# Two mixed-attention MLP layers, then a modulated recurrent and grid-attention block

A Trainium2 kernel in Tile, and a series of changes to it. Each change is traced through the code, then its result is given.

The kernel runs two layers of gated linear attention, sparse softmax attention and spatial gating, each followed by a gated MLP, then a modulated block with a bidirectional scan and grid attention. Float32 operands are split into a rounded F32R part and a remainder, and TensorE forms three products in one of eight PSUM banks of `ps`. ScalarE and VectorE evacuate the banks into the `SLOTS` tiles of `big`, while weights stream through `wraw` and `whl`. Python generators, stepped in the order of `WEAVE` and `WEAVE2`, fix the order in which the code writes its tiles. The framework derives the semaphores from tile accesses and gives each tile its slot at its first write.

## The inputs

The reference program's inputs, by name, type and shape:

~~~text
x: float32 [1, 512, 1024]
attn_norm: float32 [2, 1024]
w_in: float32 [2, 1024, 2600]
cmp_pos_k: float32 [2, 32, 64]
cmp_w1_k: float32 [2, 2048, 256]
cmp_w2_k: float32 [2, 256, 64]
cmp_pos_v: float32 [2, 32, 64]
cmp_w1_v: float32 [2, 2048, 256]
cmp_w2_v: float32 [2, 256, 64]
gla_w_up: float32 [2, 16, 128]
gla_b_up: float32 [2, 128]
gla_norm: float32 [2, 64]
sg_ln_g: float32 [2, 256]
sg_ln_b: float32 [2, 256]
sg_w: float32 [2, 4, 128, 128]
sg_b: float32 [2, 4, 128]
w_out: float32 [2, 1024, 1024]
ffn_norm: float32 [2, 1024]
w_gate: float32 [2, 1024, 2816]
w_up: float32 [2, 1024, 2816]
w_down: float32 [2, 2816, 1024]
final_norm: float32 [1024]
c_2: float32 [1, 1024]
g_pre_2: float32 [1, 1024]
w_c_2: float32 [1, 1024, 3072]
b_c_2: float32 [1, 3072]
w_in_2: float32 [1, 1024, 8192]
conv_w_2: float32 [1, 4, 1024]
conv_b_2: float32 [1, 1024]
w_r_f_2: float32 [1, 16, 64, 64]
b_r_f_2: float32 [1, 1024]
w_i_f_2: float32 [1, 16, 64, 64]
b_i_f_2: float32 [1, 1024]
lam_f_2: float32 [1, 1024]
w_r_b_2: float32 [1, 16, 64, 64]
b_r_b_2: float32 [1, 1024]
w_i_b_2: float32 [1, 16, 64, 64]
b_i_b_2: float32 [1, 1024]
lam_b_2: float32 [1, 1024]
rpb_2: float32 [1, 16, 15, 31]
w_pa_2: float32 [1, 1024, 1024]
w_pb_2: float32 [1, 1024, 1024]
w_o_2: float32 [1, 1024, 1024]
g_final_2: float32 [1024]
~~~

## The kernel

This version passes the check below. Parts that the changes do not touch are left out, as marked.

~~~python
import math
from contextlib import ExitStack
import numpy as np
import concourse.bass as bass
from concourse import mybir
F32 = mybir.dt.float32
F32R = mybir.dt.float32r
I32 = mybir.dt.int32
AF = mybir.ActivationFunctionType
ALU = mybir.AluOpType
AX = mybir.AxisListType.X
PSUM = bass.MemoryType.PSUM
P = 128
S = 512
D = 1024
KT = D // P
NT = S // P
DFF = 2816
FT = DFF // P
LAYERS = 2
EPS = 1e-6
NEG = -1e30
GELU_C = math.sqrt(2.0 / math.pi)
LEVELS = (32, 16, 8, 4, 2, 1)
NAW = ((8, 32, 0), (0, 32, 8), (0, 32, 24), (0, 24, 40))
SLOTS = 74
M2_K = {0: 3, 3: 3, 6: 2}
WEAVE = "kgcgqgqgqkgqgcgaqvkaqqvgvgvcggskgrgramgscaagaamaaaaaaaaaasagaa"
WEAVE2 = "pprnprrnrpnrnprpnrrrpnnprrrnprnnrpnprnrnprrnprrrwnpnrprnpnrnrpwrwnrwpnnwrwnwwwn"
AHEAD = 2
def body(tc, a, out):
    nc = tc.nc
    V, A, G, T = nc.vector, nc.scalar, nc.gpsimd, nc.tensor
    dma = nc.sync.dma_start
    dmag = nc.gpsimd.dma_start
    def mm(o, l, r, st=True, sp=True):
        T.matmul(o, l, r, start=st, stop=sp)
    ctx = ExitStack()
    def pool(name, bufs=1, space=None, stack=None):
        kw = {"space": space} if space is not None else {}
        return (stack or ctx).enter_context(tc.tile_pool(name=name, bufs=bufs, **kw))
    const = pool("const")
    small = pool("small", 2)
    big = pool("big", SLOTS)
    wraw = pool("wraw", 3)
    whl = pool("whl", 3)
    ps = pool("ps", 8, PSUM)
    dram = pool("dram", 1, bass.MemoryType.DRAM)
    xdram = dram.tile([P, KT, S], F32, tag="xspill", name="xspill")
    def bank():
        return ps.tile([P, S], F32, tag="bank", name="bank")
    def slot(dt=F32, shape=(P, S)):
        return big.tile(list(shape), dt, tag="b", name="b")
    def wtile(shape, tag, dt=F32, bufs=None, pl=None):
        kw = {} if bufs is None else {"bufs": bufs}
        return (pl or small).tile(list(shape), dt, tag=tag, name=tag, **kw)
    half = [slice(64 * g, 64 * g + 64) for g in range(2)]
    def tsl(t):
        return slice(t * P, (t + 1) * P)
    turn = [0, 0]
    def fetch(src, n):
        raw = wraw.tile([P, 1024], F32, tag="raw", name="raw")
        dma(raw[:, :n], src)
        return raw
    def halves(raw, nk, width):
        n = nk * width
        hi = whl.tile([P, 1024], F32R, tag="whi", name="whi")
        A.activation(hi[:, :n], raw[:, :n], AF.Copy)
        lo = whl.tile([P, 1024], F32R, tag="wlo", name="wlo")
        turn[0] += 1
        (G if turn[1] and turn[0] % turn[1] == 0 else V).tensor_tensor(lo[:, :n], raw[:, :n], hi[:, :n].bitcast(F32), op=ALU.subtract)
        return (hi[:, :n].rearrange("p (k c) -> p k c", c=width),
                lo[:, :n].rearrange("p (k c) -> p k c", c=width))
    def stream(src, nk, width):
        return halves(fetch(src, nk * width), nk, width)
    def three(o, wh, wl, xh, xl, st, sp):
        mm(o, wh, xh, st, False)
        mm(o, wh, xl, False, False)
        mm(o, wl, xh, False, sp)
    def gemm(src, act, between=None):
        o = bank()
        n = len(act)
        for c0 in range(0, n, 8):
            m = min(8, n - c0)
            wh, wl = stream(src[:, c0 * P:(c0 + m) * P], m, P)
            for i in range(m):
                k = c0 + i
                three(o[:], wh[:, i], wl[:, i], act[k][0][:], act[k][1][:], k == 0, k == n - 1)
                if between and k == n * 5 // 8:
                    between()
        return o
    def gemm_halves(src, act, done):
        po = [bank(), bank()]
        n = len(act)
        ws = [stream(src[:, c0 * P:min(c0 + 8, n) * P], min(8, n - c0), P) for c0 in range(0, n, 8)]
        for e, o in enumerate(po):
            cols = slice(256 * e, 256 * e + 256)
            for k in range(n):
                wh, wl = ws[k // 8]
                three(o[:, :256], wh[:, k % 8], wl[:, k % 8], act[k][0][:, cols], act[k][1][:, cols], k == 0, k == n - 1)
                if e and k == n * 5 // 8:
                    done(0, po[0])
        done(1, po[1])
    def gemm_late(srcs, act, order=tuple(range(KT)), late=1):
        po = [bank() for _ in srcs]
        ws = []
        for o, src in zip(po, srcs):
            wh, wl = stream(src, KT, P)
            ws.append((wh, wl))
            for k in order[:KT - late]:
                three(o[:], wh[:, k], wl[:, k], act[k][0][:], act[k][1][:], k == order[0], False)
        for k in order[KT - late:]:
            for o, (wh, wl) in zip(po, ws):
                three(o[:], wh[:, k], wl[:, k], act[k][0][:], act[k][1][:], False, k == order[-1])
        return po
    def gemm_tok_halves(chunks, act, width):
        po = [bank() for _ in range(NT)]
        for c0 in range(0, len(chunks), 2):
            ws = [stream(src, kn, width) for src, kn in chunks[c0:c0 + 2]]
            for e in range(2):
                k = sum(kn for _, kn in chunks[:c0])
                for (_, kn), (wh, wl) in zip(chunks[c0:c0 + 2], ws):
                    for i in range(kn):
                        for t in (2 * e, 2 * e + 1):
                            three(po[t][:, :width], act[k][0][:, tsl(t)], act[k][1][:, tsl(t)], wh[:, i], wl[:, i], k == 0, k == KT - 1)
                        k += 1
        return po
    def gemm_tok(chunks, act, width, raws=None):
        po = [bank() for _ in range(NT)]
        k = 0
        for n, (src, kn) in enumerate(chunks):
            wh, wl = halves(raws[n], kn, width) if raws else stream(src, kn, width)
            for i in range(kn):
                for t in range(NT):
                    three(po[t][:, :width], act[k][0][:, tsl(t)], act[k][1][:, tsl(t)], wh[:, i], wl[:, i], k == 0, k == KT - 1)
                k += 1
        return po
    def cload(name, shape, dt=F32, src=None):
        t = const.tile(list(shape), dt, tag=name, name=name)
        dma(t[:], a[name] if src is None else src)
        return t
# ... lines 142 to 150 left out
    ones = const.tile([P, 1], F32, tag="ones", name="ones")
    V.memset(ones[:], 1.0)
    half_ = const.tile([P, 16], F32, tag="half", name="half")
    V.memset(half_[:], 0.5)
    mhalf = const.tile([P, 16], F32, tag="mhalf", name="mhalf")
    V.memset(mhalf[:], -0.5)
    fing = const.tile([P, KT], F32, tag="fing", name="fing")
# ... lines 158 to 160 left out
    tiny = const.tile([P, 1], F32, tag="tiny", name="tiny")
    V.memset(tiny[:], 1e-34)
    class Sumsq:
        def __init__(self, eng=G):
            self.acc, self.last, self.bank, self.eng = None, None, None, eng
        def add(self, src, scale=1.0):
            sq = slot()
            A.activation(sq[:], src, AF.Square, scale=scale)
            if self.acc is None:
                self.acc = sq
            elif self.last is None or self.bank:
                self.last = sq
            else:
                self.eng.tensor_tensor(self.acc[:], self.acc[:], self.last[:], op=ALU.add)
                self.last = sq
        def begin(self):
            self.eng.tensor_tensor(self.acc[:], self.acc[:], self.last[:], op=ALU.add)
            self.bank, self.last = bank(), None
            for t in range(NT):
                mm(self.bank[:, t:t + 1], self.acc[:, tsl(t)], ones[:], t == 0, False)
        def sums(self):
            if self.bank:
                for t in range(NT):
                    mm(self.bank[:, t:t + 1], self.last[:, tsl(t)], ones[:], False, t == NT - 1)
                return self.bank
            p = bank()
            for t in range(NT):
                mm(p[:, t:t + 1], self.acc[:, tsl(t)], ones[:], True, False)
                mm(p[:, t:t + 1], self.last[:, tsl(t)], ones[:], False, True)
            return p
    def tok_stat(acc, n):
        p = acc.sums()
        m = small.tile([P, NT], F32, tag="m_st", name="m_st")
        V.tensor_scalar(m[:], p[:, :NT], 1.0 / n, EPS, op0=ALU.mult, op1=ALU.add)
        return m
    def rsqrt(m, w):
        r = small.tile([P, 16], F32, tag="rs", name="rs")
        G.tensor_tensor(r[:, :w], m, mhalf[:, :w], op=ALU.pow)
        return r
    def bcast(r, copied=True):
        p = bank()
        for t in range(NT):
            mm(p[:, tsl(t)], r[:, t:t + 1].to_broadcast([P, P]), ident[:])
        if not copied:
            return p
        b = slot()
        A.activation(b[:], p[:], AF.Copy)
        return b
    def pair():
        return slot(F32R), slot(F32R)
    def feed(src, gcol):
        h, l_ = pair()
        A.activation(h[:], src, AF.Copy, scale=gcol)
        V.scalar_tensor_tensor(l_[:], src, gcol, h[:].bitcast(F32), op0=ALU.mult, op1=ALU.subtract)
        return h, l_
    def split(src, hi, lo, scale=1.0):
        A.activation(hi, src, AF.Copy, scale=scale)
        if scale == 1.0:
            V.tensor_tensor(lo, src, hi.bitcast(F32), op=ALU.subtract)
        else:
            V.scalar_tensor_tensor(lo, src, scale, hi.bitcast(F32), op0=ALU.mult, op1=ALU.subtract)
    def gelu2(dst, src, w, t1, t2):
        A.activation(t1[:, :w], src, AF.Square, scale=math.sqrt(0.044715))
        V.scalar_tensor_tensor(t1[:, :w], t1[:, :w], 1.0, src, op0=ALU.add, op1=ALU.mult)
        A.activation(t2[:, :w], t1[:, :w], AF.Tanh, scale=GELU_C)
        V.scalar_tensor_tensor(dst, t2[:, :w], 1.0, src, op0=ALU.add, op1=ALU.mult)
# ... lines 227 to 229 left out
    def second_constants():
        nonlocal c2, mod, nsp, nsp2, hb, sc_
        c2 = cload("c2", [P, 16, KT])
        mod = const.tile([P, 3, KT], F32, tag="mod", name="mod")
        sc_ = const.tile([P, KT], F32, tag="silc", name="silc")
# ... lines 235 to 237 left out
        nsp = const.tile([P, 2, KT], F32, tag="nsp", name="nsp")
        tl = const.tile([P, 2, KT], F32, tag="tl", name="tl")
# ... lines 240 to 245 left out
        nsp2 = const.tile([P, 2, KT], F32, tag="nsp2", name="nsp2")
        V.tensor_scalar(nsp2[:], nsp[:], 2.0, None, op0=ALU.mult)
        hb = const.tile([P, 4, KT], F32, tag="hb", name="hb")
        V.tensor_scalar(hb[:], c2[:, 9:13], 0.5, None, op0=ALU.mult)
    def modulation():
        for n in range(3):
            ma = [slot(), slot()]
            for k in range(KT):
                raw = wraw.tile([P, 1024], F32, tag="raw", name="raw")
# ... lines 255 to 268 left out
    for l in range(LAYERS):
# ... lines 270 to 281 left out
        V.memset(kcb[:], 0.0)
        vc = wtile([P, P], "vc", pl=lp)
        cm = wtile([P, NT, 32], "cm", pl=lp)
        bs = wtile([P, 2, P], "sgbs", pl=lp)
        fold = wtile([P, 64], "fold", pl=lp)
        for e in range(2):
            G.tensor_copy(fold[half[e]], ident[half[e], half[e]])
        wi = a["w_in_t"][l]
        def proj(i):
            return gemm(wi[i], act)
        po = gemm_tok([(a["w_in_m2"][l][:, k0 * 296:(k0 + kn) * 296], kn) for k0, kn in M2_K.items()], act, 296,
                      raws if l == 0 else None)
        if l == 0:
            for j in range(KT):
# ... lines 296 to 304 left out
        for t in range(NT):
            V.tensor_scalar(ga[:, t], po[t][:, 256:296], rs[:, t:t + 1], None, op0=ALU.mult)
            A.activation(sv[t // 2][:, t % 2], po[t][:, :256], AF.Copy, scale=rs[:, t:t + 1])
        A.activation(gate[:], ga[:, :, :24], AF.Tanh, scale=0.5)
        V.tensor_scalar(gate[:], gate[:], 0.5, 0.5, op0=ALU.mult, op1=ALU.add)
        vT = [slot(shape=(P, 2, 2, P)) for _ in range(2)]
        gv = [slot(shape=(P, 2, 256)) for _ in range(2)]
        ogla = [pair(), pair()]
        osg = [pair(), pair()]
        onsa = []
        trig = [slot(), slot()]
        amask = slot()
        kd = [None] * 4
        qn = [None] * 4
        kl = [None] * 4
        qs = [None] * 8
        def values():
            po = [bank() for _ in range(NT)]
            for kk in range(4):
                wh, wl = stream(a["w_in_m1"][l, kk], 2, 512)
                for k in (2 * kk, 2 * kk + 1):
                    for t in range(NT):
                        three(po[t][:], act[k][0][:, tsl(t)], act[k][1][:, tsl(t)], wh[:, k % 2], wl[:, k % 2], k == 0, k == KT - 1)
                if kk < 3:
                    yield
            for t in range(NT):
                A.activation(vT[t // 2][:, t % 2].rearrange("p a b -> p (a b)"), po[t][:, :256], AF.Copy, scale=rs[:, t:t + 1])
                A.activation(gv[t // 2][:, t % 2], po[t][:, 256:], AF.Copy, scale=rs[:, t:t + 1])
            yield
        def gla():
# ... lines 335 to 347 left out
            V.tensor_scalar(mn[:], pz[:], gw[:, 128:129], 0.0, op0=ALU.add, op1=ALU.min)
            V.tensor_tensor(mn[:], mn[:], ab[:], op=ALU.subtract)
            b = slot()
            for c in range(8):
                cs = slice(64 * c, 64 * c + 64)
                V.tensor_tensor_scan(b[:, cs], ones[:].to_broadcast([P, 64]), mn[:, cs], 0.0, op0=ALU.mult, op1=ALU.add)
            yield
# ... lines 355 to 371 left out
            def gram(h, kk, qq, n):
                p = bank()
                hr = slice(32 * h, 32 * h + 32)
                for t in range(NT):
                    for s4 in range(n):
                        o0 = 32 * s4 * (4 // n)
                        c0 = t * P + o0
                        q0 = c0 if n == 4 else c0 + 32
                        mm(p[o0:o0 + 32, t * 32:t * 32 + 32], kk[hr, c0:c0 + 32], qq[hr, q0:q0 + 32])
                return p[:, :P].rearrange("p (t i) -> p t i", t=NT)
            def level(s_):
# ... lines 383 to 385 left out
                X = slot()
# ... lines 387 to 399 left out
            for li, s_ in enumerate(LEVELS):
                X = Xs[li]
# ... lines 402 to 465 left out
            mg = small.tile([P, 16], F32, tag="gm", name="gm")
# ... lines 467 to 482 left out
        def gla_gate():
            for hp in range(2):
                p = proj(10 + hp)
                r1 = slot()
                V.tensor_tensor(r1[:], p[:], rb[:], op=ALU.mult)
                t1 = slot()
                A.activation(t1[:], r1[:], AF.Tanh, scale=0.5)
                V.scalar_tensor_tensor(r1[:], t1[:], 1.0, r1[:], op0=ALU.add, op1=ALU.mult)
                gr.append(r1)
                yield
        def compress(which):
# ... lines 494 to 511 left out
            yield
            ph = bank()
            for i in range(16):
                mm(ph[half[i % 2], :256], blk[i // 8][:, i % 8].rearrange("p g c -> p (g c)"), w1[i // 2][:, i % 2], i < 2, i > 13)
            hs2 = wtile([P, 256], "c_hs2", pl=lp, bufs=2)
            A.copy(hs2[:], ph[:, :256])
            yield
            p = bank()
            for f in range(2):
                mm(p[:, half[f]], hs2[:, tsl(f)], fold[:])
            hs = wtile([P, P], "c_hs", pl=lp, bufs=2)
            A.copy(hs[:], p[:, :P])
# ... lines 524 to 531 left out
            w2 = wtile([P, 2, 256], "c_w2", pl=lp, bufs=2)
            dma(*((w2[:], a["cmp_w2k"][l]) if which == 0 else (w2[:, :, :64], a["cmp_w2v"][l])))
            yield
            if which == 0:
                pk = bank()
                for s_ in range(2):
                    for f in range(2):
                        mm(pk[:, s_ * 64:s_ * 64 + 64], w2[:, f, tsl(s_)], hid[:, f], f == 0, f == 1)
                tg = wtile([P, 2, 64], "c_tg", pl=lp)
                dma(tg[:], a["c_trigc"])
# ... lines 542 to 546 left out
                for g in range(2):
                    V.tensor_scalar(kcb[half[g], g], kcT[half[g], 32 * g:32 * g + 32], 0.0625, None, op0=ALU.mult)
            else:
                for g in range(2):
                    pv = bank()
                    for f in range(2):
                        mm(pv[:, :64], hds[g][:, f].rearrange("p a c -> p (a c)"), w2[:, f, :64], f == 0, f == 1)
                    A.activation(vc[:, half[g]], pv[:, :64], AF.Copy, scale=0.5)
            yield
        def rotary():
            for e in range(2):
                dma(trig[e][:], a["c_trig"][:, e])
            dma(amask[:], a["c_amask"])
            def finish(i, q1, q2):
                qr = slot()
                V.tensor_tensor(qr[:], q1[:], trig[0][:], op=ALU.mult)
                G.tensor_tensor(q2[:], q2[:], trig[1][:], op=ALU.mult)
                V.tensor_tensor(qr[:], qr[:], q2[:], op=ALU.add)
                if i < 4:
                    qn[i] = qr
                for g in range(2):
                    o = half[1 - g]
                    s_ = half[g]
                    t_ = slot(F32R)
                    if i < 4:
                        qs[4 * g + i] = t_
                        A.activation(t_[s_], qr[s_], AF.Copy, scale=0.125)
                        V.scalar_tensor_tensor(t_[o], qr[s_], 0.125, t_[s_].bitcast(F32), op0=ALU.mult, op1=ALU.subtract)
                    else:
                        kd[2 * (i - 4) + g] = t_
                        A.activation(t_[s_], qr[s_], AF.Copy)
                        A.activation(t_[o], qr[s_], AF.Copy)
                        l_ = slot(F32R)
                        G.memset(l_[o].bitcast(F32), 0.0)
                        V.tensor_tensor(l_[s_], qr[s_], t_[s_].bitcast(F32), op=ALU.subtract)
                        kl[2 * (i - 4) + g] = l_
            prev = None
            for i in (4, 5, 0, 1, 2, 3):
                p = proj(i)
                q1 = slot()
                V.tensor_tensor(q1[:], p[:], rb[:], op=ALU.mult)
                q2 = slot()
                for b_ in range(4):
                    dmag(q2[32 * b_:32 * b_ + 32], q1[32 * (b_ ^ 1):32 * (b_ ^ 1) + 32])
                if prev:
                    finish(*prev)
                prev = (i, q1, q2)
                yield
            finish(*prev)
            yield
        def gating():
            gb2 = slot(shape=(P, 2, 256))
            dma(gb2[:], a["sg_gb"][l].partition_broadcast(P))
            wT = slot(shape=(P, 4, P))
            dma(wT[:], a["sg_wT"][l])
            G.affine_select(wT[:], wT[:], pattern=[[0, 4], [1, P]], compare_op=ALU.is_ge, fill=0.0, base=0, channel_multiplier=-1)
            for g in range(4):
                dma(bs[half[g % 2], g // 2], a["sg_b"][l, g].partition_broadcast(64))
            mv = small.tile([P, NT, 2], F32, tag="sgmv", name="sgmv")
            for th in range(2):
                gelu2(sv[th].rearrange("p a b -> p (a b)"), sv[th].rearrange("p a b -> p (a b)"), S, slot(), slot())
            for t in range(NT):
                bst = small.tile([P, 6], F32, tag="sgst", name="sgst")
                V.bn_stats(bst[:], sv[t // 2][:, t % 2])
                V.bn_aggr(mv[:, t], bst[:])
            var = small.tile([P, NT], F32, tag="sgvar", name="sgvar")
            V.tensor_scalar(var[:], mv[:, :, 1], 4.0 * EPS, None, op0=ALU.add)
            rl = rsqrt(var[:], NT)
            for t in range(NT):
                vg = sv[t // 2][:, t % 2]
                V.tensor_scalar(vg, vg, mv[:, t, 0:1], rl[:, t:t + 1], op0=ALU.subtract, op1=ALU.mult)
                G.tensor_tensor(vg, vg, gb2[:, 0], op=ALU.mult)
                G.tensor_tensor(vg, vg, gb2[:, 1], op=ALU.add)
            us = []
            for gp_ in range(2):
                p = proj(12 + gp_)
                u = slot()
                V.tensor_tensor(u[:], p[:], rb[:], op=ALU.mult)
                gelu2(u[:], u[:], S, slot(), slot())
                us.append(u)
                yield
            for gp_ in range(2):
                u = us[gp_]
                p = bank()
                for t in range(NT):
                    for par in range(2):
                        g = 2 * gp_ + par
                        mm(p[half[par], tsl(t)], sv[t // 2][:, t % 2, 64 * g:64 * g + 64], wT[:, g])
                s1 = slot()
                V.tensor_tensor(s1.rearrange("p (t i) -> p t i", t=NT), p.rearrange("p (t i) -> p t i", t=NT),
                                bs[:, gp_, None, :].to_broadcast([P, NT, P]), op=ALU.add)
                V.tensor_tensor(s1[:], s1[:], u[:], op=ALU.mult)
                split(s1[:], osg[gp_][0][:], osg[gp_][1][:], 0.5)
            yield
        pcT = []
        def compressed():
            dma(cm[:], a["c_cmask"])
            pcs = []
            for ih in range(2):
                p = bank()
                pv = p.rearrange("p (q h c) -> p q h c", q=NT, h=4)
                for qb in range(NT):
                    for i in range(2):
                        mm(pv[:, qb, 2 * i:2 * i + 2], qn[2 * ih + i][:, tsl(qb)], kcb[:])
                pc = slot(shape=(P, NT, 4, 32))
                pcf = pc.rearrange("p q h c -> p (q h) c")
                V.tensor_tensor(pc[:], pv, cm[:, :, None, :].to_broadcast([P, NT, 4, 32]), op=ALU.add)
                mx = small.tile([P, 16], F32, tag="cmx", name="cmx")
                V.tensor_reduce(mx[:], pcf, axis=AX, op=ALU.max)
                V.tensor_scalar(mx[:], mx[:], -1e29, None, op0=ALU.max)
                V.tensor_tensor(pcf, pcf, mx[:, :, None].to_broadcast([P, 16, 32]), op=ALU.subtract)
                A.activation(pc[:], pc[:], AF.Exp)
                sm = small.tile([P, 16], F32, tag="csm", name="csm")
                V.tensor_reduce(sm[:], pcf, axis=AX, op=ALU.add)
                V.tensor_scalar(sm[:], sm[:], 1e-30, None, op0=ALU.max)
                V.reciprocal(sm[:], sm[:])
                for i in range(2):
                    sv_ = sm.rearrange("p (q i g) -> p q i g", q=NT, i=2)[:, :, i]
                    V.tensor_tensor(sv_, sv_, gate[:, :, 6 * ih + 3 * i::12], op=ALU.mult)
                G.tensor_tensor(pcf, pcf, sm[:, :, None].to_broadcast([P, 16, 32]), op=ALU.mult)
                pcs.append(pc)
            yield
            for ih in range(2):
                p = bank()
                for qb in range(NT):
                    T.transpose(p[:, tsl(qb)], pcs[ih][:, qb].rearrange("p h c -> p (h c)"), ident[:])
                t_ = slot()
                A.activation(t_[:], p[:], AF.Copy)
                pcT.append(t_)
            yield
        def soft(i, path):
            bc, sc_q1 = bank(), slot()
            ph = []
            for g in range(2):
                h = 4 * g + i
                ba, bb_ = bank(), bank()
                sa, sb = slot(), slot()
                bk = [ba[:, :128], bc[:, 256 * g:256 * g + 256], ba[:, 128:], bb_[:]]
                pg = [sa[:, :128], sc_q1[:, 256 * g:256 * g + 256], sa[:, 128:], sb[:]]
                nm = small.tile([P, NT], F32, tag="nm", name="nm", bufs=6)
                dn = small.tile([P, NT], F32, tag="dn", name="dn", bufs=6)
                for qb in (3, 0, 2, 1):
                    w = (qb + 1) * P
                    p = bk[qb]
                    mm(p, qs[h][:, tsl(qb)], kd[2 * path + g][:, :w], True, False)
                    mm(p, qs[h][:, tsl(qb)], kl[2 * path + g][:, :w], False, True)
                    V.tensor_tensor_reduce(out=pg[qb], in0=p, in1=amask[:, S - w:], op0=ALU.add, op1=ALU.min,
                                           scale=-1.0, scalar=-NEG, accum_out=nm[:, qb:qb + 1])
                for qb in (3, 0, 2, 1):
                    A.activation(pg[qb], pg[qb], AF.Exp, bias=nm[:, qb:qb + 1], scale=-1.0, accum_out=dn[:, qb:qb + 1])
                V.reciprocal(dn[:], dn[:])
                V.tensor_tensor(dn[:], dn[:], gate[:, :, h * 3 + 1 + path], op=ALU.mult)
                for qb in (3, 0, 2, 1):
                    V.tensor_scalar(pg[qb], pg[qb], dn[:, qb:qb + 1], None, op0=ALU.mult)
                ph.append(pg)
                yield ph
        def weighted(ph, path, po_):
            sT = [[None] * NT, [None] * NT]
            def tr(p, g, kb, c0):
                for qb in range(kb, NT):
                    T.transpose(p[:, c0 + (qb - kb) * P:c0 + (qb - kb + 1) * P], ph[g][qb][:, tsl(kb)], ident[:])
            def pv(kb):
                for g in range(2):
                    mm(po_[half[g], kb * P:], vT[kb // 2][:, kb % 2, path, half[g]], sT[g][kb], path == 0 and kb == 0, False)
            for g in range(2):
                p = bank()
                t_ = slot()
                tr(p, g, 0, 0)
                (V.tensor_copy if g else A.copy)(t_[:], p[:])
                sT[g][0] = t_[:]
            yield
            for g in range(2):
                p = bank()
                t_ = slot()
                tr(p, g, 1, 0)
                tr(p, g, 3, 384)
                A.copy(t_[:], p[:])
                sT[g][1], sT[g][3] = t_[:, :384], t_[:, 384:]
            p = bank()
            t_ = slot()
            for g in range(2):
                tr(p, g, 2, 256 * g)
                sT[g][2] = t_[:, 256 * g:256 * g + 256]
            A.copy(t_[:], p[:])
            yield
            for kb in (0, 1, 3, 2):
                pv(kb)
            yield
        def attend():
            seq = [(i, path) for i in range(4) for path in range(2)]
            ph = []
            done = None
            for n in range(AHEAD):
                for r_ in soft(*seq[n]):
                    yield
                ph.append(r_)
            late = None
            def heads(i, po_):
                for g in range(2):
                    rows = slice(64 * (i % 2) + 32 * g, 64 * (i % 2) + 32 * g + 32)
                    mm(po_[half[g]], vc[rows, half[g]], pcT[i // 2][rows], False, True)
                o_ = pair()
                split(po_[:], o_[0][:], o_[1][:])
                onsa.append(o_)
            def finish(w_, i, path, po_):
                next(w_)
                if path == 1:
                    heads(i, po_)
            for n, (i, path) in enumerate(seq):
                nx = soft(*seq[n + AHEAD]) if n + AHEAD < len(seq) else None
                if path == 0:
                    po_ = bank()
                w_ = weighted(ph[n], path, po_)
                if nx:
                    next(nx)
                next(w_)
                if late:
                    finish(*late)
                yield
                if nx:
                    ph.append(next(nx))
                next(w_)
                late = (w_, i, path, po_)
                yield
            finish(*late)
        tasks = {"v": values(), "g": gla(), "r": gla_gate(), "k": compress(0), "c": compress(1), "q": rotary(),
                 "s": gating(), "m": compressed(), "a": attend()}
        for c in WEAVE:
            next(tasks[c], None)
        for t in tasks.values():
            for _ in t:
                pass
        turn[1] = 0
        heads = ogla + osg + onsa
        x = [slot() for _ in range(KT)]
        for j in range(KT):
            dma(x[j][:], (a["x"] if l == 0 else xdram)[:, j])
        act = []
        acc = Sumsq()
        po = gemm_late([a["w_out"][l, j] for j in range(2)], heads, (4, 5, 6, 2, 3, 7, 0, 1), 3)
        for j in range(KT):
            p = po[j] if j < 2 else gemm(a["w_out"][l, j], heads)
            V.tensor_tensor(x[j][:], x[j][:], p[:], op=ALU.add)
            act.append(feed(x[j][:], norms[:, 2 + l, j:j + 1]))
            acc.add(x[j][:])
        st.close()
        if l == 0:
            second_constants()
        filler = modulation() if l == 0 else iter(())
        uh = []
        for f in range(FT):
# ... lines 798 to 802 left out
            elif f == 1:
                pg, pu = early
            else:
                pg = gemm(a["w_gate"][l, f], act)
                pu = gemm(a["w_up"][l, f], act)
# ... lines 808 to 814 left out
            V.scalar_tensor_tensor(u1[:], g1[:], 0.5, u1[:], op0=ALU.mult, op1=ALU.mult)
            u_ = pair()
            split(u1[:], u_[0][:], u_[1][:])
            uh.append(u_)
            next(filler, None)
            if f % 8 == 7:
                next(filler, None)
        for _ in filler:
            pass
        act = []
        acc = Sumsq()
        acc2 = Sumsq() if last else None
        for j in range(KT - 1 if last else KT):
            p = gemm(a["w_down"][l, j], uh)
            V.tensor_tensor(x[j][:], x[j][:], p[:], op=ALU.add)
# ... lines 830 to 835 left out
    hsc = small.tile([P, KT], F32, tag="hsc", name="hsc")
# ... lines 837 to 843 left out
    def modulated(e, j):
        cols = slice(256 * e, 256 * e + 256)
        t1 = slot()
        t_ = t1[:, :256]
        hi, lo = act[j][0][:, cols], act[j][1][:, cols]
        V.tensor_tensor(t_, x[j][:, cols], rb2[e][:, :256], op=ALU.mult)
        A.activation(hi, t_, AF.Identity, bias=mod[:, 0, j:j + 1], scale=hsc[:, j:j + 1])
        V.tensor_scalar(t_, t_, hsc[:, j:j + 1], mod[:, 0, j:j + 1], op0=ALU.mult, op1=ALU.add)
        V.tensor_tensor(lo, t_, hi.bitcast(F32), op=ALU.subtract)
    def normed(e, p):
# ... lines 854 to 863 left out
        m2 = small.tile([P, 2], F32, tag="m2_st", name="m2_st")
# ... lines 865 to 878 left out
    def proj2(i):
        return gemm(w2[i], act)
    def silu2(p):
        z = slot()
        A.activation(z[:], p[:], AF.Tanh, scale=0.5)
        V.scalar_tensor_tensor(z[:], z[:], 1.0, p[:], op0=ALU.add, op1=ALU.mult)
        return z
    ya = []
    def recurrent():
        for j0 in range(0, KT, 2):
# ... lines 889 to 924 left out
            for j in range(j0, j0 + 2):
                hh = []
                for d in range(2):
# ... lines 928 to 931 left out
                    h_ = slot()
                    rv = slice(None, None, -1) if d else slice(None)
                    V.tensor_tensor_scan(h_[:, rv], ae[:, rv], gi[:, rv], 0.0, op0=ALU.mult, op1=ALU.add)
                    hh.append(h_)
                V.tensor_tensor(hh[0][:], hh[0][:], hh[1][:], op=ALU.add)
                V.scalar_tensor_tensor(hh[0][:], hh[0][:], 0.5, sz[j][:], op0=ALU.mult, op1=ALU.mult)
                y_ = pair()
                split(hh[0][:], y_[0][:], y_[1][:])
                ya.append(y_)
            yield
# ... lines 942 to 944 left out
    nmask = np_.tile([P, 3, 256], F32, tag="nmask", name="nmask")
    dma(nmask[:], a["c_nmask"])
    vg = {}
    def grid_values(hv):
        vs = [[slot() for _ in range(2)] for _ in range(NT)]
        po = (gemm_tok if hv else gemm_tok_halves)([(a["w_v_2"][hv, kk], 2) for kk in range(4)], act, 512)
        for t in range(NT):
            vr = slot()
            (V.tensor_copy if t % 2 else A.copy)(vr[:], po[t][:])
            for j, (lo_, hi_, c0) in enumerate(NAW):
                n = hi_ - lo_
                for w in (2 * t, 2 * t + 1):
                    r0 = 64 * (w % 2) + c0
                    dmag(vs[j][w // 4][n * (w % 4):n * (w % 4) + n], vr[r0:r0 + n])
        vg[hv] = vs
    def grid_scores(hp, nq, nk):
        pts = []
        for e in range(2):
# ... lines 963 to 965 left out
            bm = wtile([P, 3, 256], "nbm", pl=np_, bufs=2)
            for m_, (lo_, hi_, c0) in enumerate((NAW[0], NAW[1], NAW[3])):
                n = hi_ - lo_
                G.tensor_tensor(bm[:, m_, :8 * n].rearrange("p (w c) -> p w c", c=n), bt[:, :, lo_:hi_],
                                nmask[:, m_, :8 * n].rearrange("p (w c) -> p w c", c=n), op=ALU.add)
            nm = small.tile([P, NT], F32, tag="nm", name="nm", bufs=6)
            dn = small.tile([P, NT], F32, tag="dn", name="dn", bufs=6)
            pq = [slot(shape=(P, 2, 256)) for _ in range(2)]
            bk = [bank(), bank()]
            for j, (lo_, hi_, c0) in enumerate(NAW):
                n = hi_ - lo_
                p = bk[j // 2][:, 256 * (j % 2):256 * (j % 2) + 8 * n]
                for part in range(2):
                    mm(p, nq[e][:, tsl(j)], nk[e][part].rearrange("d (r c) -> d r c", c=64)[:, :, c0:c0 + n], part == 0, part == 1)
                V.tensor_tensor_reduce(out=pq[j // 2][:, j % 2, :8 * n], in0=p, in1=bm[:, (0, 1, 1, 2)[j], :8 * n],
                                       op0=ALU.add, op1=ALU.min, scale=-1.0, scalar=-NEG, accum_out=nm[:, j:j + 1])
            for j, (lo_, hi_, c0) in enumerate(NAW):
                w = pq[j // 2][:, j % 2, :8 * (hi_ - lo_)]
                A.activation(w, w, AF.Exp, bias=nm[:, j:j + 1], scale=-1.0, accum_out=dn[:, j:j + 1])
            V.reciprocal(dn[:], dn[:])
            V.tensor_scalar(dn[:], dn[:], 0.5, None, op0=ALU.mult)
            for j, (lo_, hi_, c0) in enumerate(NAW):
                w = pq[j // 2][:, j % 2, :8 * (hi_ - lo_)]
                V.tensor_scalar(w, w, dn[:, j:j + 1], None, op0=ALU.mult)
            pts.append(pq)
        return pts
    def grid_turn(pts):
        sTs = []
        for j, (lo_, hi_, c0) in enumerate(NAW):
            n = 4 * (hi_ - lo_)
            p = bank()
            pv = p.rearrange("p (e b q) -> p e b q", e=2, b=2)
            for e in range(2):
                for b_ in range(2):
                    T.transpose(pv[:n, e, b_], pts[e][j // 2][:, j % 2, b_ * n:(b_ + 1) * n], ident[:])
            sT = slot(shape=(P, 2, 2, P))
            A.copy(sT[:n], pv[:n])
            sTs.append(sT)
        return sTs
    def grid_out(hp, sTs, z):
        po_ = bank()
        for j, (lo_, hi_, c0) in enumerate(NAW):
            n = 4 * (hi_ - lo_)
            for b_ in range(2):
                for e in range(2):
                    d0 = 64 * ((2 * hp + e) % 8)
                    mm(po_[half[e], tsl(j)], vg[hp // 4][j][b_][:n, d0:d0 + 64], sTs[j][:n, e, b_], b_ == 0, b_ == 1)
        V.tensor_tensor(z.rearrange("p (r j c) -> p j r c", r=8, c=16), po_.rearrange("p (j r c) -> p j r c", j=4, c=16),
                        z.rearrange("p (r j c) -> p j r c", r=8, c=16), op=ALU.mult)
        y_ = pair()
        split(z[:], y_[0][:], y_[1][:])
        yb.append(y_)
    qk, zs = {}, {}
    def grid_proj():
        for hp in range(KT):
            if hp % 4 == 0:
                grid_values(hp // 4)
                yield
            p = proj2(16 + hp)
            q_ = slot()
            A.activation(q_.rearrange("p (j r c) -> p r j c", j=4, c=16), p.rearrange("p (r j c) -> p r j c", j=4, c=16),
                         AF.Copy, scale=0.125)
            nq = [slot(F32R), slot(F32R)]
            for e in range(2):
                A.activation(nq[e][half[e]], q_[half[e]], AF.Copy)
                V.tensor_tensor(nq[e][half[1 - e]], q_[half[e]], nq[e][half[e]].bitcast(F32), op=ALU.subtract)
            p = proj2(24 + hp)
            nk = [[slot(F32R), slot(F32R)] for _ in range(2)]
            for e in range(2):
                hi, lo = nk[e]
                A.activation(hi[half[e]], p[half[e]], AF.Copy)
                A.activation(hi[half[1 - e]], p[half[e]], AF.Copy)
                G.memset(lo[half[1 - e]].bitcast(F32), 0.0)
                V.tensor_tensor(lo[half[e]], p[half[e]], hi[half[e]].bitcast(F32), op=ALU.subtract)
            qk[hp] = nq, nk
            yield
            zs[hp] = silu2(proj2(32 + hp))
            yield
    def grid_attend():
        for hp in range(KT):
            pts = grid_scores(hp, *qk.pop(hp))
            yield
            sTs = grid_turn(pts)
            yield
            grid_out(hp, sTs, zs.pop(hp))
            yield
    gates = []
    def merge_gates():
        for j in range(KT):
            for n in range(2):
                p = proj2(40 + 8 * n + j)
                g_ = slot()
                A.activation(g_[:], p[:], AF.Tanh, scale=0.5)
                gates.append(g_)
                yield
    tasks = {"r": recurrent(), "p": grid_proj(), "n": grid_attend(), "w": merge_gates()}
    for n, c in enumerate(WEAVE2):
        next(tasks[c], None)
        if n == 0:
            rb1 = bcast(rsqrt(tok_stat(acc, D)[:], NT))
        if n < KT:
            G.tensor_tensor(x[n][:], x[n][:], rb1[:], op=ALU.mult)
            A.activation(x[n][:], x[n][:], AF.Copy, scale=norms[:, 4, n:n + 1])
            dma(xdram[:, n], x[n][:])
    for c in "rpn":
# ... lines 1071 to 1074 left out
    for j in range(KT):
        t_ = []
        for n, (y, w) in enumerate(((ya, "w_pa"), (yb, "w_pb"))):
            if len(gates) <= 2 * j + n:
                next(tasks["w"])
            g_, gates[2 * j + n] = gates[2 * j + n], None
            p = gemm(a[w][j], y)
            V.scalar_tensor_tensor(g_[:], g_[:], 1.0, p[:], op0=ALU.add, op1=ALU.mult)
            t_.append(g_)
        V.tensor_tensor(t_[0][:], t_[0][:], t_[1][:], op=ALU.add)
        h_ = pair()
        A.activation(h_[0][:], t_[0][:], AF.Copy, scale=0.5)
        V.scalar_tensor_tensor(h_[1][:], t_[0][:], 0.5, h_[0][:].bitcast(F32), op0=ALU.mult, op1=ALU.subtract)
        mg.append(h_)
    acc = Sumsq()
# ... lines 1090 to 1099 left out
    def finish(e, p):
        xl = xo[KT - 1][:, 256 * e:256 * e + 256]
        V.scalar_tensor_tensor(xl, p[:, :256], mod[:, 2, KT - 1:KT], xl, op0=ALU.mult, op1=ALU.add)
        sq = slot()
        A.activation(sq[:, :256], xl, AF.Square)
        A.activation(xl, xl, AF.Copy, scale=c2[:, 15, KT - 1:KT])
        p = bank()
        for t in range(2):
            mm(p[:, t:t + 1], acc.acc[:, tsl(2 * e + t)], ones[:], True, False)
            mm(p[:, t:t + 1], sq[:, tsl(t)], ones[:], False, True)
        m1 = small.tile([P, 2], F32, tag="m_fin", name="m_fin")
        V.tensor_scalar(m1[:], p[:, :2], 1.0 / D, EPS, op0=ALU.mult, op1=ALU.add)
        rs.append(rsqrt(m1[:], 2))
# ... lines 1113 to 1127 left out
    ctx.close()
def _chunks(w, nk):
    n = w.shape[1] // P
    return np.ascontiguousarray(w.reshape(nk, P, n, P).transpose(2, 1, 0, 3).reshape(n, P, nk * P))
def _moving(w, nk, width):
    return np.ascontiguousarray(w.reshape(nk, P, width).transpose(1, 0, 2).reshape(P, nk * width))
def _cols(v):
    return np.ascontiguousarray(v.reshape(-1, P).T)
def _constants():
# ... lines 1137 to 1141 left out
    def trig(pos):
        ang = pos.astype(f)[None, :] * inv[:, None]
        co, si = np.cos(ang).astype(f), np.sin(ang).astype(f)
        return np.concatenate([co, co, co, co]), np.concatenate([-si, si, -si, si])
# ... lines 1146 to 1169 left out
    for n, j in enumerate((0, 1, 3)):
# ... lines 1171 to 1175 left out
        m[:, n, :8 * (hi - lo)] = np.tile(np.where(ok, f(0), f(NEG)), (1, 8))
# ... lines 1177 to 1249 left out
def kernel(**inputs):
# ... lines 1251 to 1255 left out
    args = {k: nc.dram_tensor(k, v.shape, mybir.dt.from_np(v.dtype), kind="ExternalInput").ap() for k, v in arrays.items()}
    o = nc.dram_tensor("out", (P, KT, S), F32, kind="ExternalOutput").ap()
# ... lines 1258 to 1263 left out
~~~

## The check

Each version is built for the chip and then run in the instruction-level simulator with its race detector on. The run must end, and the outputs must be finite and agree with the reference within bounds. A version can fail by a data race (a PSUM bank conflict among them), a semaphore race, a deadlock, NaN or inf, wrong values, a read of memory that it has not written, or a refusal by the build. The simulator fills memory that was never written with NaN and refuses most reads of bytes that still belong to an earlier tile. Tile gives a tile its slot at its first write; tiles of one tag take their slots in the order in which the code first writes them, while other ready work may be reordered; a deadlock over slots is found when the kernel is built.

## Change 1, to the kernel above

~~~diff
--- before.py
+++ after.py
@@ -23,7 +23,7 @@
 GELU_C = math.sqrt(2.0 / math.pi)
 LEVELS = (32, 16, 8, 4, 2, 1)
 NAW = ((8, 32, 0), (0, 32, 8), (0, 32, 24), (0, 24, 40))
-SLOTS = 74
+SLOTS = 72
 M2_K = {0: 3, 3: 3, 6: 2}
 WEAVE = "kgcgqgqgqkgqgcgaqvkaqqvgvgvcggskgrgramgscaagaamaaaaaaaaaasagaa"
 WEAVE2 = "pprnprrnrpnrnprpnrrrpnnprrrnprnnrpnprnrnprrnprrrwnpnrprnpnrnrpwrwnrwpnnwrwnwwwn"
@@ -316,7 +316,7 @@
         amask = slot()
         kd = [None] * 4
         qn = [None] * 4
-        kl = [None] * 4
+        kl = [None] * 2
         qs = [None] * 8
         def values():
             po = [bank() for _ in range(NT)]
@@ -562,7 +562,9 @@
                 V.tensor_tensor(qr[:], q1[:], trig[0][:], op=ALU.mult)
                 G.tensor_tensor(q2[:], q2[:], trig[1][:], op=ALU.mult)
                 V.tensor_tensor(qr[:], qr[:], q2[:], op=ALU.add)
-                if i < 4:
+                if i >= 4:
+                    kl[i - 4] = slot(F32R)
+                else:
                     qn[i] = qr
                 for g in range(2):
                     o = half[1 - g]
@@ -576,10 +578,7 @@
                         kd[2 * (i - 4) + g] = t_
                         A.activation(t_[s_], qr[s_], AF.Copy)
                         A.activation(t_[o], qr[s_], AF.Copy)
-                        l_ = slot(F32R)
-                        G.memset(l_[o].bitcast(F32), 0.0)
-                        V.tensor_tensor(l_[s_], qr[s_], t_[s_].bitcast(F32), op=ALU.subtract)
-                        kl[2 * (i - 4) + g] = l_
+                        V.tensor_tensor(kl[i - 4][s_], qr[s_], t_[s_].bitcast(F32), op=ALU.subtract)
             prev = None
             for i in (4, 5, 0, 1, 2, 3):
                 p = proj(i)
@@ -689,7 +688,7 @@
                     w = (qb + 1) * P
                     p = bk[qb]
                     mm(p, qs[h][:, tsl(qb)], kd[2 * path + g][:, :w], True, False)
-                    mm(p, qs[h][:, tsl(qb)], kl[2 * path + g][:, :w], False, True)
+                    mm(p, qs[h][half[g], tsl(qb)], kl[path][half[g], :w], False, True)
                     V.tensor_tensor_reduce(out=pg[qb], in0=p, in1=amask[:, S - w:], op0=ALU.add, op1=ALU.min,
                                            scale=-1.0, scalar=-NEG, accum_out=nm[:, qb:qb + 1])
                 for qb in (3, 0, 2, 1):
@@ -722,6 +721,7 @@
                 tr(p, g, 3, 384)
                 A.copy(t_[:], p[:])
                 sT[g][1], sT[g][3] = t_[:, :384], t_[:, 384:]
+            pv(0)
             p = bank()
             t_ = slot()
             for g in range(2):
@@ -757,18 +757,26 @@
                 if path == 0:
                     po_ = bank()
                 w_ = weighted(ph[n], path, po_)
+                for _ in range(2):
+                    if nx:
+                        r_ = next(nx)
+                    next(w_)
+                    if done:
+                        o_ = pair()
+                        split(done[:], o_[0][:], o_[1][:])
+                        onsa.append(o_)
+                        done = None
+                    yield
                 if nx:
-                    next(nx)
-                next(w_)
-                if late:
-                    finish(*late)
-                yield
-                if nx:
-                    ph.append(next(nx))
-                next(w_)
-                late = (w_, i, path, po_)
-                yield
-            finish(*late)
+                    ph.append(r_)
+                if path == 1:
+                    for g in range(2):
+                        rows = slice(64 * (i % 2) + 32 * g, 64 * (i % 2) + 32 * g + 32)
+                        mm(po_[half[g]], vc[rows, half[g]], pcT[i // 2][rows], False, True)
+                    done = po_
+            o_ = pair()
+            split(done[:], o_[0][:], o_[1][:])
+            onsa.append(o_)
         tasks = {"v": values(), "g": gla(), "r": gla_gate(), "k": compress(0), "c": compress(1), "q": rotary(),
                  "s": gating(), "m": compressed(), "a": attend()}
         for c in WEAVE:
@@ -975,8 +983,8 @@
             for j, (lo_, hi_, c0) in enumerate(NAW):
                 n = hi_ - lo_
                 p = bk[j // 2][:, 256 * (j % 2):256 * (j % 2) + 8 * n]
-                for part in range(2):
-                    mm(p, nq[e][:, tsl(j)], nk[e][part].rearrange("d (r c) -> d r c", c=64)[:, :, c0:c0 + n], part == 0, part == 1)
+                mm(p, nq[e][:, tsl(j)], nk[e].rearrange("d (r c) -> d r c", c=64)[:, :, c0:c0 + n], True, False)
+                mm(p, nq[e][half[e], tsl(j)], nk[2][half[e]].rearrange("d (r c) -> d r c", c=64)[:, :, c0:c0 + n], False, True)
                 V.tensor_tensor_reduce(out=pq[j // 2][:, j % 2, :8 * n], in0=p, in1=bm[:, (0, 1, 1, 2)[j], :8 * n],
                                        op0=ALU.add, op1=ALU.min, scale=-1.0, scalar=-NEG, accum_out=nm[:, j:j + 1])
             for j, (lo_, hi_, c0) in enumerate(NAW):
@@ -1030,13 +1038,11 @@
                 A.activation(nq[e][half[e]], q_[half[e]], AF.Copy)
                 V.tensor_tensor(nq[e][half[1 - e]], q_[half[e]], nq[e][half[e]].bitcast(F32), op=ALU.subtract)
             p = proj2(24 + hp)
-            nk = [[slot(F32R), slot(F32R)] for _ in range(2)]
+            nk = [slot(F32R), slot(F32R), slot(F32R)]
             for e in range(2):
-                hi, lo = nk[e]
-                A.activation(hi[half[e]], p[half[e]], AF.Copy)
-                A.activation(hi[half[1 - e]], p[half[e]], AF.Copy)
-                G.memset(lo[half[1 - e]].bitcast(F32), 0.0)
-                V.tensor_tensor(lo[half[e]], p[half[e]], hi[half[e]].bitcast(F32), op=ALU.subtract)
+                A.activation(nk[e][half[e]], p[half[e]], AF.Copy)
+                A.activation(nk[e][half[1 - e]], p[half[e]], AF.Copy)
+                V.tensor_tensor(nk[2][half[e]], p[half[e]], nk[e][half[e]].bitcast(F32), op=ALU.subtract)
             qk[hp] = nq, nk
             yield
             zs[hp] = silu2(proj2(32 + hp))
~~~

The change cuts `SLOTS` to 72, shares the key remainders in two `kl` tiles and `nk[2]`, places `pv(0)` in the second stage of `weighted`, and rewrites the loop of `attend` around `done`. Two things are to be checked: whether `po_` has received `pv` for every `kb` exactly once when `split` reads it, and whether 72 slots hold every `big` tile that is live at once.

`weighted` has three stages, each closed by a `yield`: the transposes for key block 0; those for blocks 1, 3 and 2, now with `pv(0)` among them; and `for kb in (0, 1, 3, 2):`, which issues every `pv(kb)`. The new loop in `attend` calls `next(w_)` under `for _ in range(2):`, and `finish`, which held the third `next(w_)`, is no longer called. Each generator stays at its second `yield`, so the third stage never runs.

Per `g`, `po_` thus receives `pv(0)` from each path and the `vc` product: two of eight `pv` products. The path-0 `pv(0)` starts the sum over all 512 columns, so `split` reads finite numbers. Query blocks 1 to 3 lack key blocks 1 to 3, although `dn` normalised over them.

`SLOTS` loses two, and `kl` shrinks from four tiles to two, so `attend` has two slots and two tiles fewer. A shortage could only delay a first write or stop the build. It cannot supply the missing products, and `onsa` carries wrong attention into `w_out`.

Verdict: it gives wrong values.

Result: the version gave wrong values.

~~~text
output 0 (1, 512, 1024): relative error 4.645e-01 (under 2e-2 is asked for); farthest at (0, 489, 855): -2.0206027030944824 for -62.37389373779297
~~~

## Change 2, to the kernel above

~~~diff
--- before.py
+++ after.py
@@ -975,8 +975,8 @@
             for j, (lo_, hi_, c0) in enumerate(NAW):
                 n = hi_ - lo_
                 p = bk[j // 2][:, 256 * (j % 2):256 * (j % 2) + 8 * n]
-                for part in range(2):
-                    mm(p, nq[e][:, tsl(j)], nk[e][part].rearrange("d (r c) -> d r c", c=64)[:, :, c0:c0 + n], part == 0, part == 1)
+                mm(p, nq[e][:, tsl(j)], nk[e].rearrange("d (r c) -> d r c", c=64)[:, :, c0:c0 + n], True, False)
+                mm(p, nq[e][half[e], tsl(j)], nk[2][half[e]].rearrange("d (r c) -> d r c", c=64)[:, :, c0:c0 + n], False, True)
                 V.tensor_tensor_reduce(out=pq[j // 2][:, j % 2, :8 * n], in0=p, in1=bm[:, (0, 1, 1, 2)[j], :8 * n],
                                        op0=ALU.add, op1=ALU.min, scale=-1.0, scalar=-NEG, accum_out=nm[:, j:j + 1])
             for j, (lo_, hi_, c0) in enumerate(NAW):
@@ -1030,13 +1030,11 @@
                 A.activation(nq[e][half[e]], q_[half[e]], AF.Copy)
                 V.tensor_tensor(nq[e][half[1 - e]], q_[half[e]], nq[e][half[e]].bitcast(F32), op=ALU.subtract)
             p = proj2(24 + hp)
-            nk = [[slot(F32R), slot(F32R)] for _ in range(2)]
+            nk = [slot(F32R), slot(F32R), slot(F32R)]
             for e in range(2):
-                hi, lo = nk[e]
-                A.activation(hi[half[e]], p[half[e]], AF.Copy)
-                A.activation(hi[half[1 - e]], p[half[e]], AF.Copy)
-                G.memset(lo[half[1 - e]].bitcast(F32), 0.0)
-                V.tensor_tensor(lo[half[e]], p[half[e]], hi[half[e]].bitcast(F32), op=ALU.subtract)
+                A.activation(nk[e][half[e]], p[half[e]], AF.Copy)
+                A.activation(nk[e][half[1 - e]], p[half[e]], AF.Copy)
+                V.tensor_tensor(nk[2][half[e]], p[half[e]], nk[e][half[e]].bitcast(F32), op=ALU.subtract)
             qk[hp] = nq, nk
             yield
             zs[hp] = silu2(proj2(32 + hp))
~~~

The change replaces the four `nk` tiles of a head pair by three, keeping both heads' remainders in `nk[2]` and multiplying them over `half[e]` only. Two things are to be checked: whether `nq[e][half[e]]` and `nk[2][half[e]]` hold the rounded query and the key remainder of the same head, and whether the half-height matmul adds to the sum that the first matmul started in `p`.

`nq[e][half[e]]` is the rounded copy of `q_[half[e]]`, and `nq[e][half[1 - e]]` is the query remainder. Both halves of `nk[e]` hold the rounded key copied from `p[half[e]]`, and `nk[2][half[e]]` is `p[half[e]]` minus that key. The 128-row matmul gives rounded query times rounded key plus query remainder times rounded key. The 64-row matmul gives rounded query times key remainder of the same head `e`. The removed tile held zeros in the other half, which added nothing. The two passes of `e` write both halves of `nk[2]`, and each matmul reads only its own.

Both matmuls write the same `p`: 128 partitions and `8 * n` columns, 192 or 256. The first has start True and the second False. The Trainium skill's TensorE page states that matmuls complete in program order, and its PSUM page that a matmul without the start flag adds where the bit is set. The next `j` in a bank clears bits only after this pair, and the data stay. Three products reach each score.

Verdict: it passes the check.

Result: the version passed the check.

## Change 3, on top of change 2

~~~diff
--- before.py
+++ after.py
@@ -23,6 +23,7 @@
 GELU_C = math.sqrt(2.0 / math.pi)
 LEVELS = (32, 16, 8, 4, 2, 1)
 NAW = ((8, 32, 0), (0, 32, 8), (0, 32, 24), (0, 24, 40))
+NAB = (0, 192, 192, 448)
 SLOTS = 74
 M2_K = {0: 3, 3: 3, 6: 2}
 WEAVE = "kgcgqgqgqkgqgcgaqvkaqqvgvgvcggskgrgramgscaagaamaaaaaaaaaasagaa"
@@ -316,7 +317,7 @@
         amask = slot()
         kd = [None] * 4
         qn = [None] * 4
-        kl = [None] * 4
+        kl = [None] * 2
         qs = [None] * 8
         def values():
             po = [bank() for _ in range(NT)]
@@ -562,7 +563,9 @@
                 V.tensor_tensor(qr[:], q1[:], trig[0][:], op=ALU.mult)
                 G.tensor_tensor(q2[:], q2[:], trig[1][:], op=ALU.mult)
                 V.tensor_tensor(qr[:], qr[:], q2[:], op=ALU.add)
-                if i < 4:
+                if i >= 4:
+                    kl[i - 4] = slot(F32R)
+                else:
                     qn[i] = qr
                 for g in range(2):
                     o = half[1 - g]
@@ -576,10 +579,7 @@
                         kd[2 * (i - 4) + g] = t_
                         A.activation(t_[s_], qr[s_], AF.Copy)
                         A.activation(t_[o], qr[s_], AF.Copy)
-                        l_ = slot(F32R)
-                        G.memset(l_[o].bitcast(F32), 0.0)
-                        V.tensor_tensor(l_[s_], qr[s_], t_[s_].bitcast(F32), op=ALU.subtract)
-                        kl[2 * (i - 4) + g] = l_
+                        V.tensor_tensor(kl[i - 4][s_], qr[s_], t_[s_].bitcast(F32), op=ALU.subtract)
             prev = None
             for i in (4, 5, 0, 1, 2, 3):
                 p = proj(i)
@@ -689,7 +689,7 @@
                     w = (qb + 1) * P
                     p = bk[qb]
                     mm(p, qs[h][:, tsl(qb)], kd[2 * path + g][:, :w], True, False)
-                    mm(p, qs[h][:, tsl(qb)], kl[2 * path + g][:, :w], False, True)
+                    mm(p, qs[h][half[g], tsl(qb)], kl[path][half[g], :w], False, True)
                     V.tensor_tensor_reduce(out=pg[qb], in0=p, in1=amask[:, S - w:], op0=ALU.add, op1=ALU.min,
                                            scale=-1.0, scalar=-NEG, accum_out=nm[:, qb:qb + 1])
                 for qb in (3, 0, 2, 1):
@@ -722,15 +722,16 @@
                 tr(p, g, 3, 384)
                 A.copy(t_[:], p[:])
                 sT[g][1], sT[g][3] = t_[:, :384], t_[:, 384:]
+            pv(0)
             p = bank()
             t_ = slot()
             for g in range(2):
                 tr(p, g, 2, 256 * g)
                 sT[g][2] = t_[:, 256 * g:256 * g + 256]
             A.copy(t_[:], p[:])
-            yield
-            for kb in (0, 1, 3, 2):
-                pv(kb)
+            pv(1)
+            pv(3)
+            pv(2)
             yield
         def attend():
             seq = [(i, path) for i in range(4) for path in range(2)]
@@ -740,35 +741,31 @@
                 for r_ in soft(*seq[n]):
                     yield
                 ph.append(r_)
-            late = None
-            def heads(i, po_):
-                for g in range(2):
-                    rows = slice(64 * (i % 2) + 32 * g, 64 * (i % 2) + 32 * g + 32)
-                    mm(po_[half[g]], vc[rows, half[g]], pcT[i // 2][rows], False, True)
-                o_ = pair()
-                split(po_[:], o_[0][:], o_[1][:])
-                onsa.append(o_)
-            def finish(w_, i, path, po_):
-                next(w_)
-                if path == 1:
-                    heads(i, po_)
             for n, (i, path) in enumerate(seq):
                 nx = soft(*seq[n + AHEAD]) if n + AHEAD < len(seq) else None
                 if path == 0:
                     po_ = bank()
                 w_ = weighted(ph[n], path, po_)
+                for _ in range(2):
+                    if nx:
+                        r_ = next(nx)
+                    next(w_)
+                    if done:
+                        o_ = pair()
+                        split(done[:], o_[0][:], o_[1][:])
+                        onsa.append(o_)
+                        done = None
+                    yield
                 if nx:
-                    next(nx)
-                next(w_)
-                if late:
-                    finish(*late)
-                yield
-                if nx:
-                    ph.append(next(nx))
-                next(w_)
-                late = (w_, i, path, po_)
-                yield
-            finish(*late)
+                    ph.append(r_)
+                if path == 1:
+                    for g in range(2):
+                        rows = slice(64 * (i % 2) + 32 * g, 64 * (i % 2) + 32 * g + 32)
+                        mm(po_[half[g]], vc[rows, half[g]], pcT[i // 2][rows], False, True)
+                    done = po_
+            o_ = pair()
+            split(done[:], o_[0][:], o_[1][:])
+            onsa.append(o_)
         tasks = {"v": values(), "g": gla(), "r": gla_gate(), "k": compress(0), "c": compress(1), "q": rotary(),
                  "s": gating(), "m": compressed(), "a": attend()}
         for c in WEAVE:
~~~

The change keeps key remainders in two `kl` tiles, moves the `pv` calls into the second stage of `weighted`, and has `attend` split each finished `po_` later through `done`. Two things are to be checked: whether the eight `ps` banks suffice while `done` waits for its `split`, and whether each `po_` receives all its `pv` products, from written `sT` tiles, before the `vc` matmul closes it.

The `vc` matmuls and `done = po_` follow the `yield` of path 1's second stage, so they run in the same step as the next `next(nx)`, the next first stage and the `split`. In that step `soft` holds `bc`, `ba` and `bb_`: with `done`, four banks of eight. The first stage copies each `p` out before asking for the next. The new `po_` is first written by `pv(0)` in its second stage, after the `split`, so two sums are never open together. Attention needs four banks at its peak, as it did before the change.

The two `next(w_)` run both stages. `sT[g][0]` is copied in the first; blocks 1 and 3 precede `pv(0)`, and block 2's `A.copy(t_[:], p[:])` precedes `pv(1)`, `pv(3)`, `pv(2)`. The widths 512, 384, 128 and 256 match `po_[half[g], kb * P:]`. Start is True only at path 0, block 0, over all columns. Eight products per `g` precede the `vc` matmul, and the last `split` follows the loop, giving four `onsa` pairs. `kl[path][half[g]]` multiplies the rounded half of `qs[h]` with the key remainder of the same `g`.

Verdict: it passes the check.

Result: the version passed the check.
